# A change to a kernel

A Trainium2 kernel in raw Bass. Each change is traced through the code before it is run; then its result is given, and at the end why.

## The inputs

From the reference program:

~~~python
D_MODEL = 1024
BATCH = 1
SEQ = 512
DEPTH = 1
D_MIX = D_MODEL
D_RWKV = D_MIX // 2
D_S5 = D_MIX - D_RWKV
RWKV_HEAD = 64
N_RWKV_HEADS = D_RWKV // RWKV_HEAD
LORA_W = 64
LORA_A = 64
LORA_G = 128
S5_CH = 16
N_S5_GROUPS = D_S5 // S5_CH
S5_STATE = 64
D_FF = ((8 * D_MODEL // 3 + 255) // 256) * 256
D_SHIFT = 3 * D_RWKV + LORA_W + LORA_A + LORA_G
D_IN = D_SHIFT + D_S5
NORM_EPS = 1e-6
LNX_EPS = 64e-5
DT_MIN = 1e-3
DT_MAX = 1e-1
DEPTH_2 = 2
GROUP_WIDTH = D_MODEL // 2
D_MIX_2 = 3 * GROUP_WIDTH
BLOCK = 128
RMS_EPS = 1e-6
NEG_INF = -1e30
MLA_HEADS = 8
MLA_NOPE_DIM = 64
MLA_ROPE_DIM = 32
MLA_QK_DIM = MLA_NOPE_DIM + MLA_ROPE_DIM
MLA_V_DIM = 64
MLA_Q_LORA = 256
MLA_KV_LORA = 128
ROPE_THETA = 10000.0
CONV_DIM = GROUP_WIDTH
CONV_WIDTH = 3
SWA_HEADS = 8
SWA_KV_HEADS = 2
SWA_GROUP = SWA_HEADS // SWA_KV_HEADS
SWA_HEAD_DIM = 64
SWA_WINDOW = 128
IN_COLS = sum(IN_SPLITS)
_drawn_inputs = setup_inputs
def setup_inputs(seed=0):
    out = dict(first_inputs(seed))
    for name, value in second_inputs(seed + 1).items():
        if name != "x":
            out[name + "_2"] = value
    return out
def setup_inputs(seed=0):
    import zlib
    import numpy as np
    out = dict(_drawn_inputs(seed))
    spreads = {}
    factors = {'b_ada': 2.753,
     'rw_a0': 4.243,
     'rw_lnx_w': 3.896,
     'rw_lnx_b': 8.0,
     's5_a_re': 8.0,
     's5_b_glu': 8.0,
     'norm_g_2': 2.782,
     'mla_q_a_norm_2': 8.0,
     'mla_kv_a_norm_2': 8.0,
     'mla_q_norm_2': 8.0,
     'mla_k_norm_2': 8.0,
     'swa_q_norm_2': 8.0,
     'swa_k_norm_2': 8.0,
     'swa_sinks_2': 4.698}
    for name, (base, spread) in spreads.items():
        noise = np.random.default_rng([zlib.crc32(name.encode()), seed]).standard_normal(out[name].shape)
        drawn = base * np.exp(spread * noise) if base else spread * noise
        out[name] = __import__('jax').numpy.asarray(drawn.astype(out[name].dtype))
    for name, factor in factors.items():
        out[name] = (out[name] * factor).astype(out[name].dtype)
    return out
~~~

## The kernel

This version passes the check below. Parts that the changes do not touch are left out, as marked.

~~~python
import math
import numpy as np
import concourse.bass as bass
from concourse import mybir
from contextlib import ExitStack
F32 = mybir.dt.float32
F32R = mybir.dt.float32r
ALU = mybir.AluOpType
ACT = mybir.ActivationFunctionType
AX = mybir.AxisListType
T = 512
NT = 8
DFF_T = 22
RING = 4
EARLY = 16
UNITS = 234
SBUF = 229344
FIRST = [12, 13, 4, 5, 0, 8]
# ... lines 19 to 27 stand in the diff
DECAY = math.exp(-0.5)
PCOLS = {}
def _pcols():
    at = 0
# ... lines 32 to 42 left out
CC = {}
def _ccols():
    at = 0
    for name, n in [("ident", 128), ("ones", 128), ("blk", 128), ("caus", 128), ("scan", 512),
                    ("I64", 64), ("m2L", 64), ("m2U", 64), ("mSU", 64), ("mIU", 64), ("lvl", 320), ("k", 8)]:
# ... lines 48 to 53 left out
def constants():
# ... lines 55 to 68 left out
    put("mSU", a < b)
# ... lines 70 to 83 left out
    inv = np.power(np.float32(10000.0), -np.arange(half, dtype=np.float32) / half).astype(np.float32)
# ... lines 85 to 91 left out
    def inc(self, *events):
        self.n += self.step
        for event in events:
            self.at[event] = self.n
        return self.sem, self.step
SOFAR = "all that was signalled so far"
class Count:
    def then_inc(self, *a, **kw):
        return self
# ... lines 101 to 103 left out
class Plan:
    def __init__(self, nc, d, out):
        self.nc, self.d, self.out = nc, d, out
        self.signals, self.bank, self.order, self.tiles = {}, {}, [], {}
        self.whole = set()
    def s(self, name, step=1):
        if name not in self.signals:
            self.signals[name] = Signal(name, step)
        return self.signals[name]
# ... lines 113 to 141 left out
    def kc(self, i):
        s, _ = CC["k"]
        return self.cst[:, s + i:s + i + 1]
    def pc(self, name, i=0, n=1):
        s, _ = PCOLS[name]
# ... lines 147 to 155 left out
    def region(self, kb, *shape):
        n = int(np.prod(shape))
        s = int(kb * 256)
        assert s + n <= self.AF, (kb, shape, self.AF)
        a = self.ar[:, s:s + n]
        if len(shape) == 1:
            return a
        names = "abcdef"[:len(shape)]
        return a.rearrange(f"p ({' '.join(names)}) -> p {' '.join(names)}", **{x: y for x, y in zip(names[1:], shape[1:])})
# ... lines 165 to 187 left out
        self.P8R, self.P8I = R(127.125, 8, 16), R(127.625, 8, 16)
# ... lines 189 to 195 left out
        self.S = low.rearrange("p (r a) (g j) -> p r (a g) j", r=2, j=64)
# ... lines 197 to 208 left out
        self.M, self.LT, self.KA, self.KR, self.MT = (R(x, 4, 512) for x in (52, 60, 68, 76, 84))
# ... lines 210 to 215 left out
        self.ysp = [self.pair(28 + 4 * n + 56 * (n // 4), 30 + 4 * n + 56 * (n // 4)) for n in range(8)]
# ... lines 217 to 247 left out
class Engine:
    def __init__(self, k, e):
        self.k, self.e, self.passed, self.block, self.begun = k, e, {}, 0, set()
    def wait_ge(self, s, event):
        value = s.n if event is SOFAR else s.at[event] if s.sem is not None else s.at.get(event, 1)
        if self.passed.get(s.name, 0) < value:
            self.passed[s.name] = value
            self.e.wait_ge(s.sem, value)
# ... lines 256 to 262 left out
        for _ in range(n):
# ... lines 264 to 269 left out
        for _ in range(n):
# ... lines 271 to 287 left out
        for _ in range(n):
# ... lines 289 to 307 left out
class Tensor(Engine):
# ... lines 309 to 322 left out
        assert use not in self.taken
        self.taken.add(use)
        bank, emptied = self.free.pop(0)
        for s, event in emptied:
            self.wait_ge(s, event)
        self.k.bank[use] = bank
        return bank
    def give(self, use, *emptied):
        self.free.append((self.k.bank[use], emptied))
# ... lines 332 to 347 left out
    def dense(self, tile, keys, rhs, out, each=None, start=True, stop=True):
        n = len(keys)
        for i, (key, x) in enumerate(zip(keys, rhs)):
            w = self.weights(key)
            for s, event in each[i] if each else ():
                self.wait_ge(s, event)
            ins = self.mms(out, w, x, start and i == 0, stop and i == n - 1)
            self.used(ins, *([tile] if i == n - 1 else []))
# ... lines 356 to 382 left out
        self.play(PREP, z=self.in_proj(), p=self.prep(), m=self.s5_matrices(), s=s5)
        self.play(MIX, r=self.rwkv(), s=s5, a=self.ada_columns(), g=self.group_norm(), o=self.begin_outs())
# ... lines 385 to 471 left out
    def s5_matrices(self):
# ... lines 473 to 476 left out
        for b in (0, 1):
            ps = self.take(("ks", b))
            for i in range(4):
                for ri in range(2):
                    for q in range(4):
                        g = 16 * b + 4 * i + q
                        f, gp = slice(64 * (g % 2), 64 * (g % 2) + 64), g // 2
                        at = 256 * ri + 16 * gp
                        ins = self.mm(ps[32 * q:32 * q + 32, i * 128:i * 128 + 128], k.BBw[f, at:at + 32],
                                      k.W[f, ri, gp, 0:8, :].rearrange("p d c -> p (d c)"), ri == 0, ri == 1)
# ... lines 487 to 489 left out
        for g in range(0, 16, 2):
            ps = self.take(("vm", g))
            for gg in (g, g + 1):
                for ri in range(2):
                    o = ((gg - g) * 2 + ri) * 128
                    ins = self.tr(ps[:, o:o + 128], k.VT[:, gg, ri].rearrange("p d c -> p (d c)"))
# ... lines 496 to 499 left out
    def in_proj(self):
        k = self.k
        for n in U_TILES + Z_ORDER[6:]:
            ps = self.take(("in", n))
            self.dense(("in", n), [("in", n, r) for r in range(8)], k.Hs, ps[:, :])
            self.give(("in", n), (k.s("u"), n - 14) if n >= 14 else (k.s("z"), n))
            yield
    def s5_apply(self):
        k = self.k
        pe, act = k.s("s5_pe"), k.s("s5_act")
        yield
        yield
        for ri in range(2):
            for h in range(2):
                ps = self.take(("e", ri, h))
                self.wait_ge(k.s("ug", 16), 7)
                self.wait_ge(k.s("mat_act"), ("vm", 14))
                for g in range(16 * h, 16 * h + 16):
                    gp, par = g // 2, 64 * (g % 2)
                    ins = self.mm(ps[par:par + 64, (gp - 8 * h) * 64:(gp - 8 * h) * 64 + 64],
                                  k.VM[:, gp, ri, par:par + 64], k.UG[:, g, :], True, True)
# ... lines 521 to 537 stand in the diff
                        f, gp = slice(64 * par, 64 * par + 64), 8 * half + i
                        ins = self.mm(ps[par][:, i * 64 + 1:i * 64 + 64],
                                      k.W[f, ri, gp, 1:9, :].rearrange("p d c -> p (d c)"), k.S[f, ri, gp, 0:63], False, ri == 1)
            ins.then_inc(*pe.inc(("yg", half)))
# ... lines 542 to 547 left out
        for n in range(4):
            ps = self.take(("glu", n))
            each = [[(act, ("hi", r)), (k.s("s5_dve"), ("lo", r))] for r in range(4)]
            self.dense(("glu", n), [("glu", n, r) for r in range(4)], k.ZP, ps[:, :], each)
            self.give(("glu", n), (act, ("gate", n)))
            yield
        ps = self.take("s5norm")
        for n in range(4):
            self.wait_ge(act, ("sq", n))
# ... lines 557 to 562 stand in the diff
        pe, act, dve = k.s("prep_pe"), k.s("prep_act"), k.s("prep_dve")
        for half in range(2):
            ns = (2 * half, 2 * half + 1)
            for n in ns:
# ... lines 567 to 598 left out
    def quads(self, p, body):
        for n in range(4):
            for par in (0, 1):
                for hp in (0, 1):
                    ins = body(n, par, hp)
        return ins
    def grams(self):
        k = self.k
        pe, dve = k.s("gram_pe"), k.s("gram_dve")
# ... lines 608 to 612 left out
        for pp in range(2):
            for name, flip in (("m", 0), ("mt", 1)):
                ps = [self.take((name, pp, hp)) for hp in (0, 1)]
                for p in (2 * pp, 2 * pp + 1):
                    def gram(n, par, hp):
                        c, o, f = 2 * p + par, (p % 2) * 256 + n * 64, slice(64 * hp, 64 * hp + 64)
                        a, b = k.AR[f, n, c, 0, :], k.B[f, n, c * 64:c * 64 + 64]
                        at = 64 * (par ^ flip)
                        return self.mm(ps[hp][at:at + 64, o:o + 64], b if flip else a, a if flip else b, True, True)
                    ins = self.quads(p, gram)
                ins.then_inc(*pe.inc((name, pp)))
                for hp in (0, 1):
                    self.give((name, pp, hp), (dve, (name, pp, hp)))
            yield
        for p in range(4):
            for which in (0, 1):
                ps = [self.take(("g", p, hp, which)) for hp in (0, 1)]
                def gram(n, par, hp):
                    c, f = 2 * p + par, slice(64 * hp, 64 * hp + 64)
                    l = (k.KK[n][f, :] if which else k.B[f, n, :])[:, c * 64:c * 64 + 64]
                    return self.mm(ps[hp][64 * par:64 * par + 64, n * 128:n * 128 + 128], l,
# ... lines 634 to 640 stand in the diff
            yield
        pe, act = k.s("tok_pe"), k.s("tok_act")
        for p in range(4):
            ps = self.take(("a", p))
# ... lines 645 to 652 left out
        for p in range(4):
# ... lines 654 to 656 left out
            for h in range(8):
                for par in (0, 64):
                    r, o, hs = slice(par, par + 64), slice(64 - par, 128 - par), slice(h * 64, h * 64 + 64)
                    ins = self.mm(ps[o, hs], k.KA[r, p, hs], k.VTk[r, p, hs], True, True)
# ... lines 661 to 671 left out
    def inverse(self):
        k = self.k
        pe, act, dve, pool = k.s("inv_pe"), k.s("inv_act"), k.s("inv_dve"), k.s("inv_pool")
# ... lines 675 to 784 left out
    def begin_out(self, name, n, first, keys, each):
        k = self.k
        ps = self.take((name, n))
        self.dense(("begun", name, n), [(name, n, r) for r in keys], first, ps[:, :], each, stop=False)
    def group_norm(self):
        k = self.k
        pe, act, dve = k.s("gn_pe"), k.s("gn_act"), k.s("gn_dve")
# ... lines 792 to 809 left out
            ins = self.mm(ps[:, :], k.g2[:, n * 128:n * 128 + 128], k.ZB[:, 13, :], True, True)
            ins.then_inc(*pe.inc(("gate", n)))
            self.give(("g2", n), (dve, ("y", n)))
# ... lines 813 to 821 stand in the diff
        act, dve, pool = k.s("gn_act"), k.s("gn_dve"), k.s("gn_pool")
# ... lines 823 to 829 stand in the diff
                self.dense(("out", n), [("out", n, r) for r in range(8)], k.ysp, ps[:, :], each)
            self.give(("out", n), (k.s("x1"), n))
    def ffn(self):
# ... lines 833 to 835 left out
        for n in range(DFF_T):
            for name, s in (("gate", act), ("up", dve)):
                if n >= 2:
                    ps = self.take((name, n))
                    self.dense((name, n), [(name, n, r) for r in range(8)], k.Hs, ps[:, :])
                self.give((name, n), (s, (name, n)))
        each = [[(act, ("hi", r)), (pool, ("lo", r))] for r in range(DFF_T)]
        for n in range(8):
            ps = self.take(("down", n))
            self.dense(("down", n), [("down", n, r) for r in range(DFF_T)], k.FG, ps[:, :], each)
            self.give(("down", n), (k.s("x2"), n))
    def layer(self, l):
# ... lines 848 to 850 left out
        rest = self.dense_rest(l)
        self.weave((self.qk(l), 3), (self.some(rest, 4), 1))
        self.weave((self.heads(l), 1), (self.some(rest, 19), 1))
        self.weave((self.windows(l), 2), (rest, 1))
        act, dve, pool = k.s("y_act"), k.s("y_dve"), k.s("y_pool")
        each = [[(act, (l, "hi", r)), (pool if r % 2 else dve, (l, "lo", r))] for r in range(12)]
        o = f"o{l}"
        for n in range(8):
            if n < 4:
                self.dense((o, n), [(o, n, r) for r in range(4, 12)], k.Y[4:], k.bank[o, n][:, :], each[4:], start=False)
            else:
                ps = self.take((o, n))
                self.dense((o, n), [(o, n, r) for r in range(12)], k.Y, ps[:, :], each)
# ... lines 864 to 927 left out
    def heads(self, l):
# ... lines 929 to 956 left out
        def C(h):
# ... lines 958 to 965 left out
            ins.then_inc(*pe.inc((l, "pv", h)))
# ... lines 967 to 980 left out
        self.dense((self.name, n), [(self.name, n, r) for r in range(8)], k.Hs, ps[:, :])
        self.give((self.name, n), *emptied)
    def dense_rest(self, l):
# ... lines 984 to 1013 left out
        for _ in range(2):
# ... lines 1015 to 1031 left out
        each = [[(k.s("y_act"), (l, "hi", r)), (k.s("y_pool") if r % 2 else k.s("y_dve"), (l, "lo", r))] for r in range(4)]
# ... lines 1033 to 1098 left out
class Vector(Engine):
    def tt(self, out, a, b, op):
        return self.e.tensor_tensor(out=out, in0=a, in1=b, op=op)
# ... lines 1102 to 1107 left out
    def cp(self, out, a):
        return self.e.tensor_copy(out, a)
    def low(self, out, src, hi):
        return self.tt(out, src, hi.bitcast(F32), ALU.subtract)
    def unit(self, u):
        k = self.k
        hi, lo = k.wpair(u)
        self.wait_ge(k.s("w_hi"), u)
        if k.slot_before(u) is not None:
            self.wait_ge(k.s("dense"), ("unit", k.slot_before(u)))
# ... lines 1118 to 1123 left out
        for _ in range(14):
# ... lines 1125 to 1134 left out
        self.play(PREP, z=self.in_proj(tables), p=self.prep(), s=s5)
        self.play(MIX, r=self.rwkv(), s=s5, a=self.ada_columns(), g=self.group_norm(), o=self.begin_outs())
# ... lines 1137 to 1189 left out
    def diag(self, name, before, r):
# ... lines 1191 to 1193 left out
        self.wait_ge(k.s("norm_dve"), SOFAR)
# ... lines 1195 to 1277 left out
    def s5_tables(self):
# ... lines 1279 to 1281 left out
        PR, PI, P8R, P8I = k.PR, k.PI, k.P8R, k.P8I
        are, aim = k.pc("are", 0, 16), k.pc("aim", 0, 16)
        def V(out, a, b, op, *events):
            self.tt(out, a, b, op).then_inc(*tab.inc(*events))
        def S(out, a, s1, o1, s2=None, o2=None, *events):
# ... lines 1287 to 1293 left out
        self.wait_ge(tab, SOFAR)
        S(kf, xi, 1.0 / (2 * math.pi), ALU.mult, M, ALU.add)
        self.wait_ge(tab, SOFAR)
# ... lines 1297 to 1300 left out
        for c, x in ((c1, xi), (c2, r), (c3, r)):
            self.wait_ge(tab, SOFAR)
            F(r, kf, -c, x, ALU.mult, ALU.add)
        PIF = 3.14159250
        self.wait_ge(tab, SOFAR)
        S(cc, r, math.pi / 2, ALU.add)
        self.wait_ge(tab, SOFAR)
        S(t1, cc, math.pi, ALU.is_gt, -2 * math.pi, ALU.mult)
        self.wait_ge(tab, SOFAR)
        V(cc, cc, t1, ALU.add)
        self.wait_ge(tab, SOFAR)
# ... lines 1312 to 1322 left out
        self.wait_ge(tab, SOFAR)
        V(den, t1, t2, ALU.add)
        S(pr_, PR[:, :, 1], -1.0, ALU.add)
        self.wait_ge(tab, SOFAR)
# ... lines 1327 to 1331 left out
        self.wait_ge(tab, SOFAR)
        V(t1, t1, t2, ALU.add)
        V(t3, t3, t4, ALU.subtract)
        self.wait_ge(tab, SOFAR)
# ... lines 1336 to 1340 left out
        for lo, n in ((1, 1), (2, 2), (4, 4)):
            ar_, ai_ = bc(PR[:, :, lo], n), bc(PI[:, :, lo], n)
            br_, bi_ = PR[:, :, 1:1 + n], PI[:, :, 1:1 + n]
            self.wait_ge(tab, SOFAR)
            for i, (p, q_) in enumerate(((br_, ar_), (bi_, ai_), (br_, ai_), (bi_, ar_))):
                V(tm[:, i, :, 0:n], p, q_, ALU.mult)
            self.wait_ge(tab, SOFAR)
# ... lines 1348 to 1350 left out
        self.wait_ge(tab, SOFAR)
        self.cp(P8R[:, 0, :], PR[:, :, 8]).then_inc(*tab.inc())
        self.cp(P8I[:, 0, :], PI[:, :, 8]).then_inc(*tab.inc())
        tm2 = k.region(83, 4, 4, 16)
        for lo, n in ((1, 1), (2, 2), (4, 4)):
# ... lines 1356 to 1358 left out
            self.wait_ge(tab, SOFAR)
            for i, (p, q_) in enumerate(((br_, ar_), (bi_, ai_), (br_, ai_), (bi_, ar_))):
                V(tm2[:, i, 0:n, :], p, q_, ALU.mult)
            self.wait_ge(tab, SOFAR)
            V(P8R[:, lo:lo + n, :], tm2[:, 0, 0:n, :], tm2[:, 1, 0:n, :], ALU.subtract)
            V(P8I[:, lo:lo + n, :], tm2[:, 2, 0:n, :], tm2[:, 3, 0:n, :], ALU.add)
# ... lines 1365 to 1368 left out
        self.wait_ge(tab, SOFAR)
        S(k.NPI, PI, -1.0, ALU.mult)
        self.wait_ge(k.s("s5w", 16), 0)
        for ri, (x, y, op) in enumerate(((bre, bim, ALU.subtract), (bim, bre, ALU.add))):
            self.wait_ge(tab, SOFAR)
            V(BB[:, ri], bc(cr, 16), x, ALU.mult)
            V(t, bc(ci, 16), y, ALU.mult)
            self.wait_ge(tab, SOFAR)
            V(BB[:, ri], BB[:, ri], t, op)
        yield
        for dst, n, p0, p1, a, b, op in (
# ... lines 1380 to 1384 left out
            for g in range(0, 16, 4):
# ... lines 1386 to 1388 left out
                self.wait_ge(tab, SOFAR)
                V(dst[:, gs], powers(p0), weights(a), ALU.mult)
                V(t[:, gs], powers(p1), weights(b), ALU.mult)
                self.wait_ge(tab, SOFAR)
                V(dst[:, gs], dst[:, gs], t[:, gs], op, *(["end"] if p1 is PR and g == 12 else []))
# ... lines 1394 to 1404 left out
    def in_proj(self, tables):
        for n in U_TILES:
            self.blocks(8)
            for _ in range(2):
# ... lines 1409 to 1415 left out
    def s5_apply(self):
        k = self.k
        act, dve = k.s("s5_act"), k.s("s5_dve")
# ... lines 1419 to 1424 stand in the diff
            self.tt(out, a, b, op).then_inc(*dve.inc(*events))
        def step(dst, src, wr, wi, T1, T2, *events):
            V(T1, src, wr, ALU.mult)
            V(T2, src, wi, ALU.mult)
            self.wait_ge(dve, SOFAR)
            V(dst, dst, T1, ALU.add)
            self.wait_ge(dve, SOFAR)
            V(dst[:, 0], dst[:, 0], T2[:, 1], ALU.subtract)
            V(dst[:, 1], dst[:, 1], T2[:, 0], ALU.add, *events)
            self.wait_ge(dve, SOFAR)
        Sv = S.rearrange("p r g (b i) -> p r g b i", i=8)
        T = [k.region(129.75 + i, 2, 16, 8) for i in range(2)]
        power = lambda ap, n: ap.unsqueeze(1).unsqueeze(3).broadcast_to((128, 2, 16, n))
        for ri in range(2):
            for h in range(2):
                self.wait_ge(act, ("e", ri, h))
        for i in range(1, 8):
            step(Sv[:, :, :, :, i], Sv[:, :, :, :, i - 1], power(k.P8R[:, 0, :], 8), power(k.P8I[:, 0, :], 8), *T)
            yield
# ... lines 1444 to 1464 stand in the diff
        for n in range(4):
            self.stt(YS[:, n, :], k.U2[:, n].rearrange("p t j -> p (t j)"), k.pc("s5d", n), YS[:, n, :],
                     ALU.mult, ALU.add).then_inc(*dve.inc(("skip", n)))
# ... lines 1468 to 1472 left out
        yield
        for n in range(4):
            self.blocks(4)
# ... lines 1476 to 1481 stand in the diff
            self.stt(k.OS[:, n, :].rearrange("p (j t) -> p t j", t=8), k.OZ[:, n, :].rearrange("p (t j) -> p t j", t=8),
                     k.pc("gain", n), rr, ALU.mult, ALU.mult).then_inc(*dve.inc(("os", n)))
        yield
    def prep(self):
# ... lines 1486 to 1489 left out
        for half in range(2):
# ... lines 1491 to 1507 left out
            for n, (sg, as_, cs, gam, ig, y, q) in W:
                self.cp(k.GC[:, n, :], gam[:, :, 64]).then_inc(*dve.inc(("gc", n)))
# ... lines 1510 to 1536 left out
    def grams(self):
        k = self.k
        pe, dve = k.s("gram_pe"), k.s("gram_dve")
        yield
        for pp in range(2):
            for name, dst, m in (("m", k.M, "m2L"), ("mt", k.MT, "m2U")):
                mask = k.C(m).unsqueeze(1).unsqueeze(1).broadcast_to((128, 2, 4, 64))
                for hp in (0, 1):
                    self.wait_ge(pe, (name, pp))
                    part = dst[:, 2 * pp:2 * pp + 2, :].rearrange("p q (n a t) -> p q n a t", a=2, t=64)[:, :, :, hp, :]
                    self.tt(part, k.bank[name, pp, hp][:, :].rearrange("p (q n t) -> p q n t", q=2, t=64), mask,
                            ALU.mult).then_inc(*dve.inc((name, pp, hp)))
            yield
        mask = lambda name: k.C(name).unsqueeze(1).broadcast_to((128, 4, 64))
        for p in range(4):
            for which in (0, 1):
                for hp in (0, 1):
# ... lines 1554 to 1561 stand in the diff
            yield
        yield
        yield
    def inverse(self):
        k = self.k
        pe, dve = k.s("inv_pe"), k.s("inv_dve")
        before = k.s("gram_pool")
# ... lines 1569 to 1582 left out
    def steps(self):
        k = self.k
        pe, dve = k.s("step_pe"), k.s("step_dve")
        for p in range(4):
            self.wait_ge(pe, ("mw", p, 1))
            self.wait_ge(k.s("inv_pe"), ("t", 4, 3))
            self.cp(k.MW[:, p, 4:8].rearrange("p h a t -> p (h a t)"),
# ... lines 1590 to 1613 left out
    def group_norm(self):
        k = self.k
        pe, act, dve = k.s("gn_pe"), k.s("gn_act"), k.s("gn_dve")
# ... lines 1617 to 1631 left out
        for n in range(4):
            self.wait_ge(act, ("hi", n))
            self.low(k.ysp[n][1], y[n], k.ysp[n][0]).then_inc(*dve.inc(("lo", n)))
# ... lines 1635 to 1657 left out
    def layer(self, l):
        k = self.k
        self.latents(l)
        rest = self.dense_rest(l)
# ... lines 1662 to 1741 left out
    def heads(self, l):
# ... lines 1743 to 1746 left out
        def A(h):
            mx, nm, rs, rc = (S2[:, h % 2, i, :] for i in range(4))
            for q in (3, 2, 0, 1):
# ... lines 1750 to 1754 left out
                self.wait_ge(dve, (l, "mask", h, q))
# ... lines 1756 to 1760 left out
            self.e.reciprocal(rc, rs).then_inc(*dve.inc((l, "rc", h)))
        def B(h):
            for i, (at, n) in ((1, (512, 512)), (2, (1024, 256))):
                self.wait_ge(pe, (l, "pt", h, i))
                if h >= 2:
                    self.wait_ge(pe, (l, "pv", h - 2))
                self.cp(k.PT[h % 2][:, at:at + n], k.bank[l, "pt", h, i][:, 0:n]).then_inc(*dve.inc((l, "pt", h, i)))
        def C(h):
            r = slice(64 * (h % 2), 64 * (h % 2) + 64)
            g = k.G[r, h // 2, :]
            self.wait_ge(pe, (l, "pv", h))
            self.wait_ge(k.s("gate_act"), (l, "g", h // 2))
            self.tt(g, k.bank[l, "pv", h][r, :], g, ALU.mult).then_inc(*dve.inc((l, "y", h)))
# ... lines 1774 to 1783 left out
    def dense_rest(self, l):
# ... lines 1785 to 1796 left out
        for q in (0, 2):
            self.cp(k.WT_[:, q, 0:512], k.bank[l, "wq", q][:, :]).then_inc(*dve.inc((l, "wq", q)))
        self.wait_ge(D, (l, "wkv"))
        for j in range(2):
            v = k.bank[l, "wkv", j][:, :].rearrange("p (q w d) -> p q w d", q=2, w=2)
            self.cp(k.WT_[:, 2 * j:2 * j + 2, 512:640], v[:, :, 0, :]).then_inc(*dve.inc((l, "wk", j)))
        yield
        def gate(n):
            self.blocks(8)
            self.wait_ge(D, (name, 30 + n))
            self.cp(k.G[:, 8 + n, :], k.bank[name, 30 + n][:, :]).then_inc(*dve.inc((l, "g", 8 + n)))
        for n, _ in enumerate(self.window_norm(l)):
# ... lines 1809 to 1816 left out
        for j in range(4):
# ... lines 1818 to 1823 left out
            self.wait_ge(dve, SOFAR)
# ... lines 1825 to 1842 left out
    def window_norm(self, l):
        k = self.k
        act, dve = k.s("rest_act"), k.s("rest_dve")
        S = k.LST[:, 168:208].rearrange("p (q h) -> p q h", q=4)
# ... lines 1847 to 1860 left out
    def windows(self, l):
# ... lines 1862 to 1865 left out
        S = k.LST[:, 272:352].rearrange("p (b k h) -> p b k h", b=2, k=5)
        def A(n):
            Z, lo = k.ZZ[n % 2], 128 if n == 0 else 0
            mx, nm, rs, es, rc = (S[:, n % 2, i, :] for i in range(5))
# ... lines 1870 to 1888 left out
            self.tt(rc, rs, es, ALU.add).then_inc(*dve.inc((l, "sum", n)))
# ... lines 1890 to 1892 left out
        def B(n):
            if n == 0:
                return
            for g in range(2):
# ... lines 1897 to 1899 left out
                self.cp(k.WP[n % 2][:, g, 0, :], k.bank[l, "zt", n, g, 0][:, :]).then_inc(*dve.inc((l, "zt", n, g, 0)))
# ... lines 1901 to 1908 left out
class Scalar(Engine):
# ... lines 1910 to 1914 left out
    def cp(self, out, a):
        return self.e.activation(out, a, ACT.Copy)
    def unit(self, u):
        k = self.k
        hi, _ = k.wpair(u)
        self.wait_ge(k.landed(u), u)
        if k.slot_before(u) is not None:
            self.wait_ge(k.s("dense"), ("unit", k.slot_before(u)))
        if k.order[8 * u][0] == "glu":
            self.wait_ge(k.s("inv_pe"), ("p", 4, 3))
        self.cp(hi, k.wraw(u)).then_inc(*k.s("w_hi").inc(u))
# ... lines 1926 to 1930 left out
        for _ in self.s5_tables():
# ... lines 1932 to 1942 left out
        self.play(PREP, z=self.in_proj(), p=self.prep(), m=self.s5_matrices(), s=s5)
        self.play(MIX, r=self.rwkv(), s=s5, a=self.ada_columns(), g=self.group_norm(), o=self.begin_outs())
# ... lines 1945 to 2008 left out
    def norm_two_rows(self):
# ... lines 2010 to 2012 left out
        for r in range(8):
            self.wait_ge(k.s("norm_dve"), ("g", "x", r))
            self.cp(k.Hs[r][0], k.ntmp["f"][:, r % 2, :]).then_inc(*k.s("norm_act").inc(("g", "hi", r)))
            yield
    def ada_evict(self, g):
# ... lines 2018 to 2021 left out
        for h in (0, 1):
            self.cp(k.cols[g][:, h * 512:h * 512 + 512], k.bank["col", g, h][:, :]).then_inc(*k.s("ada_act").inc(("cols", g, h)))
    def ada_columns(self):
        self.wait_ge(self.k.s("dense"), ("in", 11))
# ... lines 2026 to 2044 left out
    def s5_matrices(self):
        k = self.k
        pe, act = k.s("mat_pe"), k.s("mat_act")
        for b in (0, 1):
            self.wait_ge(pe, ("ks", b))
            self.cp(k.KS[:, 4 * b:4 * b + 4, :].rearrange("p g d -> p (g d)"), k.bank["ks", b][:, :]).then_inc(*act.inc(("ks", b)))
        yield
        for g in range(0, 16, 2):
            self.wait_ge(pe, ("vm", g))
            self.cp(k.VM[:, g:g + 2].rearrange("p a b c -> p (a b c)"), k.bank["vm", g][:, :]).then_inc(*act.inc(("vm", g)))
            if g % 8 == 6:
                yield
    def shifted(self, n):
        k = self.k
        m = Z_ORDER.index(n)
        self.wait_ge(k.s("dense"), ("in", n))
# ... lines 2061 to 2066 left out
    def in_proj(self):
        k = self.k
        self.wait_ge(k.s("norm_dve"), ("h1", "x", 7))
        for n in range(4):
            self.blocks(8)
            self.wait_ge(k.s("dense"), ("in", 14 + n))
            self.cp(k.U[:, n], k.bank["in", 14 + n][:, :].rearrange("p (j t) -> p t j", t=8)).then_inc(*k.s("u").inc(n))
# ... lines 2074 to 2078 left out
    def s5_apply(self):
        k = self.k
        pe, act, dve = k.s("s5_pe"), k.s("s5_act"), k.s("s5_dve")
        yield
        yield
        for ri in range(2):
            for h in range(2):
                self.wait_ge(pe, ("e", ri, h))
                self.wait_ge(k.s("ud", 16), 0)
# ... lines 2088 to 2096 stand in the diff
                    k.bank["yg", q][:, :].rearrange("p (g j) -> p g j", g=8)).then_inc(*act.inc(("yg", q)))
            if q % 2:
                yield
        yield
# ... lines 2101 to 2103 left out
        for n in range(4):
            self.wait_ge(act, ("z", n))
            self.cp(k.ZP[n][0], k.Z[:, n, :]).then_inc(*act.inc(("hi", n)))
# ... lines 2107 to 2109 left out
        for n in range(4):
            self.blocks(4)
            self.wait_ge(k.s("dense"), ("glu", n))
# ... lines 2113 to 2124 left out
        for r in range(4, 8):
            self.wait_ge(dve, ("os", 3))
            self.cp(k.ysp[r][0], k.OS[:, r - 4, :]).then_inc(*k.s("gn_act").inc(("hi", r)))
        yield
    def gated_square(self, n):
        k = self.k
        self.wait_ge(k.s("s5_dve"), ("oz", n))
        if n >= 2:
            self.wait_ge(k.s("s5_pe"), ("sq", n - 2))
# ... lines 2134 to 2169 left out
    def rwkv(self):
        k = self.k
        pe, act = k.s("tok_pe"), k.s("tok_act")
        def token_major(name, p, dst):
            self.wait_ge(pe, (name, p))
            self.cp(dst, k.bank[name, p][:, :]).then_inc(*act.inc((name, p)))
        def heads(name, p, dst):
            self.wait_ge(pe, (name, p))
            self.cp(dst, k.bank[name, p][:, :].rearrange("p (h t) -> p h t", t=64)).then_inc(*act.inc((name, p)))
        self.wait_ge(k.s("dense"), ("in", 11))
        for p in range(4):
            token_major("v", p, k.VTk[:, p, :])
        yield
# ... lines 2183 to 2189 stand in the diff
            yield
        for p in range(4):
            heads("a", p, k.AX[:, 0, p])
        yield
# ... lines 2194 to 2196 left out
        pe, act = k.s("inv_pe"), k.s("inv_act")
        for l in range(5):
            for p in range(4):
                self.wait_ge(pe, ("p", l, p))
                self.cp(k.PP[:, p, :], k.bank["p", l, p][:, :]).then_inc(*act.inc(("p", l, p)))
# ... lines 2202 to 2205 left out
        for p in range(4):
            self.wait_ge(pe, ("mw", p, 0))
            self.wait_ge(k.s("inv_pe"), ("t", 4, 3))
            self.cp(k.MW[:, p, 0:4].rearrange("p h a t -> p (h a t)"),
# ... lines 2210 to 2214 left out
        for c in range(8):
            self.wait_ge(pe, ("y", c))
            self.cp(k.Y_[:, :, c * 64:c * 64 + 64],
# ... lines 2218 to 2223 left out
    def group_norm(self):
        k = self.k
        pe, act, dve = k.s("gn_pe"), k.s("gn_act"), k.s("gn_dve")
# ... lines 2227 to 2238 left out
        for n in range(4):
            self.wait_ge(dve, ("y", n))
            self.cp(k.ysp[n][0], k.Y_[:, n, :]).then_inc(*act.inc(("hi", n)))
        yield
    def ffn(self):
        k = self.k
        D, act, dve, pool = k.s("dense"), k.s("ffn_act"), k.s("ffn_dve"), k.s("ffn_pool")
        for n in range(DFF_T):
# ... lines 2247 to 2255 left out
            self.cp(k.FG[n][0], k.GT[n % 2]).then_inc(*act.inc(("hi", n)))
# ... lines 2257 to 2267 left out
    def layer(self, l):
        k = self.k
        self.latents(l)
        rest = self.dense_rest(l)
# ... lines 2272 to 2279 left out
    def out_split(self, l, m):
        k = self.k
        if m < 4:
            self.wait_ge(k.s("head_dve"), (l, "y", 2 * m + 1))
            self.wait_ge(k.s("head_pe"), (l, "pv", 7))
# ... lines 2285 to 2289 left out
        self.cp(k.Y[m][0], k.G[:, m, :]).then_inc(*k.s("y_act").inc((l, "hi", m)))
# ... lines 2291 to 2296 left out
    def latents(self, l):
# ... lines 2298 to 2308 left out
        self.cp(k.KRf, k.bank[name, 3][0:32, :]).then_inc(*act.inc((l, "rope")))
# ... lines 2310 to 2312 left out
        self.cp(k.KRt, k.bank[l, "ropet"][:, 0:128].rearrange("p (q d) -> p q d", q=4)).then_inc(*act.inc((l, "ropet")))
# ... lines 2314 to 2351 left out
    def heads(self, l):
# ... lines 2353 to 2356 left out
        def A(h):
            mx, nm, rs, rc = (S2[:, h % 2, i, :] for i in range(4))
# ... lines 2359 to 2361 left out
            for q in (3, 2, 0, 1):
                b, o = S_AT[q]
                n = 128 * (q + 1)
                self.af(k.PB[h % 2][:, P_AT[q]:P_AT[q] + n], k.bank[l, "s", h, b][:, o:o + n], ACT.Exp,
                        bias=nm[:, q:q + 1], scale=sc, acc=rs[:, q:q + 1]).then_inc(*act.inc((l, "exp", h, q)))
        def B(h):
            self.wait_ge(pe, (l, "pt", h, 0))
            if h >= 2:
                self.wait_ge(pe, (l, "pv", h - 2))
            self.cp(k.PT[h % 2][:, 0:512], k.bank[l, "pt", h, 0][:, :]).then_inc(*act.inc((l, "pt", h, 0)))
# ... lines 2372 to 2380 left out
    def dense_rest(self, l):
# ... lines 2382 to 2384 left out
        def copy(m, dst, event):
            self.wait_ge(D, (name, m))
            self.cp(dst, k.bank[name, m][:, :]).then_inc(*act.inc(event))
# ... lines 2388 to 2397 left out
        for q in (1, 3):
            self.wait_ge(D, (l, "wq"))
            self.cp(k.WT_[:, q, 0:512], k.bank[l, "wq", q][:, :]).then_inc(*act.inc((l, "wq", q)))
        for j in range(2):
            v = k.bank[l, "wkv", j][:, :].rearrange("p (q w d) -> p q w d", q=2, w=2)
            self.wait_ge(dve, (l, "wk", j))
            self.cp(k.SV[:, 2 * j:2 * j + 2, :], v[:, :, 1, :]).then_inc(*act.inc((l, "wv", j)))
        yield
        for part in self.window_norm(l):
# ... lines 2407 to 2432 left out
    def window_norm(self, l):
        k = self.k
        act, dve = k.s("rest_act"), k.s("rest_dve")
        S = k.LST[:, 168:208].rearrange("p (q h) -> p q h", q=4)
# ... lines 2437 to 2453 left out
    def windows(self, l):
        k = self.k
        pe, act, dve = k.s("win_pe"), k.s("win_act"), k.s("win_dve")
        S = k.LST[:, 272:352].rearrange("p (b k h) -> p b k h", b=2, k=5)
        def A(n):
            Z, lo = k.ZZ[n % 2], 128 if n == 0 else 0
            mx, nm, rs, es, rc = (S[:, n % 2, i, :] for i in range(5))
            yield
            self.wait_ge(dve, (l, "nm", n))
            for h in range(8):
                self.af(Z[:, h, lo:256], Z[:, h, lo:256], ACT.Exp, bias=nm[:, h:h + 1], acc=rs[:, h:h + 1]).then_inc(
# ... lines 2465 to 2468 left out
        def B(n):
            for g in range(2):
# ... lines 2471 to 2473 left out
                self.cp(k.WP[n % 2][:, g, 1, :], k.bank[l, "zt", n, g, 1][:, :]).then_inc(*act.inc((l, "zt", n, g, 1)))
        def C(n):
            self.wait_ge(pe, (l, "so", n))
            self.cp(k.SO[:, :, n * 128:n * 128 + 128],
# ... lines 2478 to 2487 left out
class Pool(Engine):
    def tt(self, out, a, b, op):
        return self.e.tensor_tensor(out=out, in0=a, in1=b, op=op)
# ... lines 2491 to 2494 left out
    def program(self):
# ... lines 2496 to 2504 left out
        self.play(PREP, s=s5)
        self.play(MIX, r=self.rwkv(), s=s5)
        for n in range(DFF_T):
            self.wait_ge(k.s("ffn_act"), ("hi", n))
            self.low(k.FG[n][1], k.GT[n % 2], k.FG[n][0]).then_inc(*k.s("ffn_pool").inc(("lo", n)))
        for l in range(2):
# ... lines 2511 to 2517 stand in the diff
            self.low(k.ysp[n][1], k.OS[:, n - 4, :], k.ysp[n][0]).then_inc(*k.s("gn_pool").inc(("lo", n)))
        yield
    def rwkv(self):
        k = self.k
        gram, gdve, inv = k.s("gram_pool"), k.s("gram_dve"), k.s("inv_pool")
        h8 = lambda ap: ap.rearrange("p (h t) -> p h t", t=64)
        mask = lambda ap: ap.unsqueeze(1).broadcast_to((128, 8, 64))
        level = lambda l: mask(k.C("lvl")[:, 64 * l:64 * l + 64])
        yield
        for pp in range(2):
            for p in (2 * pp, 2 * pp + 1):
                self.wait_ge(gdve, ("m", pp, 1))
                self.tt(h8(k.M[:, p, :]), h8(k.M[:, p, :]), mask(k.C("I64")), ALU.add).then_inc(*gram.inc(("m", -1, p)))
            for p in (2 * pp, 2 * pp + 1):
                self.wait_ge(gdve, ("mt", pp, 1))
                self.tt(h8(k.MT[:, p, :]), h8(k.MT[:, p, :]), mask(k.C("I64")), ALU.add).then_inc(*gram.inc(("t", -1, p)))
# ... lines 2534 to 2540 stand in the diff
        yield
        yield
        for l in range(5):
            for p in range(4):
                if l < 4:
                    self.wait_ge(k.s("inv_pe"), ("p", l, p))
                    self.tt(h8(k.LL[:, p, :]), h8(k.LT[:, p, :]), level(l + 1), ALU.mult).then_inc(*inv.inc(("l", l + 1, p)))
# ... lines 2548 to 2550 left out
        for _ in range(16):
            yield
    def layer(self, l):
# ... lines 2554 to 2557 left out
        if l:
            self.wait_ge(k.s("dense"), ("o0", 7))
        else:
            self.wait_ge(k.s("c2", 16), 0)
        for i, (tb, lo) in enumerate(((cs, 0), (cs, 16), (sn, 0), (sn, 16))):
# ... lines 2563 to 2570 left out
        rest = self.dense_rest(l)
        self.weave((self.qk(l), 3), (self.some(rest, 4), 1))
        self.weave((self.heads(l), 1), (self.some(rest, 19), 1))
        self.out_split(l, 1)
        self.out_split(l, 3)
        self.weave((self.windows(l), 2), (rest, 1))
# ... lines 2577 to 2626 left out
    def dense_rest(self, l):
        k = self.k
        dve, pool = k.s("rest_dve"), k.s("rest_pool")
        for _ in range(10):
            yield
        S = k.LST[:, 168:208].rearrange("p (q h) -> p q h", q=4)
# ... lines 2633 to 2651 left out
    def windows(self, l):
        k = self.k
        S = k.LST[:, 272:352].rearrange("p (b k h) -> p b k h", b=2, k=5)
# ... lines 2655 to 2667 left out
class Sync(Engine):
# ... lines 2669 to 2679 left out
    def program(self):
# ... lines 2681 to 2702 left out
        self.play(PREP, z=self.in_proj(), m=self.s5_matrices(), s=s5)
        self.wait_ge(k.s("prep_pe"), ("as", 3))
        self.e.dma_start(k.g2, d["small"][:, 1, :]).then_inc(*k.s("small", 16).inc(1))
        self.play(MIX, s=s5, a=self.ada_columns(), o=self.begin_outs())
# ... lines 2707 to 2712 left out
        self.wait_ge(k.s("dense"), ("up", 21))
# ... lines 2714 to 2718 left out
        self.wait_ge(k.s("dense"), ("down", 7))
# ... lines 2720 to 2722 left out
        for s in list(k.signals.values()):
            if s.step == 16:
                self.wait_ge(s, SOFAR)
# ... lines 2726 to 2742 left out
    def ada_columns(self):
        for _ in range(8):
            self.units(4)
            yield
    def s5_apply(self):
# ... lines 2748 to 2753 left out
        self.wait_ge(k.s("ud", 16), 0)
        for t in range(8):
            self.e.dma_start(k.UG[16 * t:16 * t + 16, :, :],
                             d["ud"][:, :, 7 - t, :].rearrange("g c j -> c g j")).then_inc(*k.s("ug", 16).inc(t))
# ... lines 2758 to 2772 stand in the diff
            self.e.dma_start(d["yd"][:, :, t, :].rearrange("g c j -> c g j"),
                             k.UG[16 * t:16 * t + 16, :, :]).then_inc(*k.s("yd", 16).inc(t))
        self.e.dma_start(k.U2.rearrange("p a t j -> p a (t j)"),
                         d["ud"].rearrange("(gt g) c t j -> (g c) gt (t j)", gt=4)).then_inc(*k.s("u2", 16).inc(0))
# ... lines 2777 to 2787 left out
    def layer(self, l):
# ... lines 2789 to 2806 left out
        if l == 0:
            self.wait_ge(k.s("dense"), ("o0", 7))
            self.e.dma_start(k.lw, d["lw"][1]).then_inc(*k.s("lw", 16).inc(1))
def _cols(a, n):
    return np.asarray(a, np.float32).reshape(n, 128).T
# ... lines 2812 to 2820 left out
def _weights(inp):
    W = {"ada": inp["w_ada"][0], "in": inp["w_in"][0], "glu": inp["s5_w_glu"][0], "out": inp["w_out"][0],
         "gate": inp["ffn_w_gate"][0], "up": inp["ffn_w_up"][0], "down": inp["ffn_w_down"][0]}
    for l in range(2):
        w = inp["w_in_2"][l]
        o = np.cumsum([0, 256, 128, 32, 512, 512, 512, 512, 512, 512, 128, 128, 512])
        part = [w[:, o[i]:o[i + 1]] for i in range(12)]
        rope = np.zeros((1024, 128), np.float32)
        rope[:, :32] = part[2]
        W[f"l{l}"] = np.concatenate([part[0], part[1], rope, part[3], part[4], part[5], part[6], part[7],
# ... lines 2831 to 2858 left out
        both = np.concatenate([f("mla_k_norm_2")[l][64:], f("mla_q_norm_2")[l][64:]])
# ... lines 2860 to 2877 left out
def _program(nc):
# ... lines 2879 to 2885 left out
    with ExitStack() as ctx:
# ... lines 2887 to 2896 left out
        def _(e):
            Tensor(k, e).program()
        @block.vector
        def _(e):
            Vector(k, e).program()
        @block.scalar
        def _(e):
            Scalar(k, e).program()
        @block.gpsimd
        def _(e):
            Pool(k, e).program()
        @block.sync
        def _(e):
# ... lines 2910 to 2927 left out
~~~

## The check

Each version is built for the chip and then run in the instruction-level simulator with its race detector on. The run must end, and the outputs must be finite and agree with the reference within bounds. A version can fail by a data race, a semaphore race, a deadlock, NaN or inf, wrong values, a read of memory that it has not written, or a refusal by the build. The simulator fills memory that was never written with NaN and refuses most reads of bytes that still belong to an earlier tile.

## Change 1, to the kernel above

~~~diff
--- before.py
+++ after.py
@@ -19,9 +19,9 @@
 Z_ORDER = FIRST + [1, 9, 6, 7, 2, 3, 10, 11]
 ADA = [(0, 1, 2, 3, 8, 9, 10, 11), (4, 5, 6, 7, 12, 13, 14, 15), *(tuple(range(n, n + 8)) for n in (16, 24, 32, 40))]
 U_TILES = [14, 15, 16, 17]
-PREP = "zpzzpz" + "smzpm" + "szpmzp" + "ssss" + "zps" + "zpss" + "zpss" + "zps" + "zps"
-MIX = ("rrsrrsrrsrrrsrarrra" + "rrrrrra" + "rrrrsrrsa" + "rrrrrrsa" + "rrrrrrrra" + "rrrsrrrra" + "rrrrrrr" + "rrrrarrrr"
-       + "ras" + "rs" * 6 + "r" + "gogoogo")
+PREP = "zpzzpz" + "smzpm" + "szpmzp" + "sssss" + "zps" + "zpss" + "zpss" + "zps" + "zps"
+MIX = ("rrrrarrrrarrrrr" + "rrrrrrrra" + "rrsrrsrrrra" + "rrsrrsrrrra" + "rrsrrsrrsrra" + "rrrrsrrsrra"
+       + "rrrrrsrsarsrs" + "rarsrrrsrsrsr" + "sgssgsg" + "oooo" + "s")
 S_AT = {3: (0, 0), 2: (1, 0), 0: (1, 384), 1: (2, 0)}
 P_AT = {3: 0, 2: 512, 0: 896, 1: 1024}
 T_AT = {0: 0, 1: 512, 3: 896, 2: 1024}
@@ -521,17 +521,18 @@
                 ins.then_inc(*pe.inc(("e", ri, h)))
                 self.give(("e", ri, h), (act, ("e", ri, h)))
                 yield
-        for _ in range(11):
+        for _ in range(1 + 7 + 7 + 2):
             yield
         for half in range(2):
             qs = (2 * half, 2 * half + 1)
             ps = [self.take(("yg", q)) for q in qs]
             self.wait_ge(k.s("tt", 16), 7)
-            self.wait_ge(k.s("s5_dve"), "states")
             for i in range(8):
                 for par in (0, 1):
                     g = 2 * (8 * half + i) + par
                     self.mm(ps[par][:, i * 64:i * 64 + 64], k.TT[:, g, :], k.UG[:, g, :], i == 0, False)
+            yield
+            self.wait_ge(k.s("s5_dve"), "states")
             for i in range(8):
                 for ri in range(2):
                     for par in (0, 1):
@@ -557,6 +558,7 @@
             ins = self.mm(ps[:, :], k.C("ones"), k.rtmp[:, n % 2, :], n == 0, n == 3)
             ins.then_inc(*pe.inc(("sq", n)))
         self.give("s5norm", (act, "ln"))
+        yield
         yield
     def prep(self):
         k = self.k
@@ -634,7 +636,8 @@
                                    k.AR[f, n, c, :, :].rearrange("p a t -> p (a t)"), True, True)
                 self.quads(p, gram).then_inc(*pe.inc(("g", p, which)))
                 for hp in (0, 1):
-                    self.give(("g", p, hp, which), (dve, ("g", p, hp, which)))
+                    self.give(("g", p, hp, which), (dve, ("g", p, hp, which)),
+                              *([] if which else [(k.s("gram_act"), ("l", p, hp))]))
             yield
             self.token_major("b", [k.B[:, n, :] for n in range(4)], [p])
             self.token_major("k", k.KK, [p])
@@ -813,9 +816,9 @@
         yield
     def begin_outs(self):
         k = self.k
-        late = [[(k.s("gn_act"), ("hi", r)), (k.s("gn_pool"), ("lo", r))] for r in range(4, 8)]
-        for n in range(4):
-            self.begin_out("out", n, k.ysp[4:], range(4, 8), late)
+        early = [[(k.s("gn_act"), ("hi", r)), (k.s("gn_dve"), ("lo", r))] for r in range(4)]
+        for n in range(4):
+            self.begin_out("out", n, k.ysp[:4], range(4), early)
             yield
     def out_one(self):
         k = self.k
@@ -823,7 +826,7 @@
         each = [[(act, ("hi", r)), (dve if r < 4 else pool, ("lo", r))] for r in range(8)]
         for n in range(8):
             if n < 4:
-                self.dense(("out", n), [("out", n, r) for r in range(4)], k.ysp[:4], k.bank["out", n][:, :], each[:4],
+                self.dense(("out", n), [("out", n, r) for r in range(4, 8)], k.ysp[4:], k.bank["out", n][:, :], each[4:],
                            start=False)
             else:
                 ps = self.take(("out", n))
@@ -1419,6 +1422,7 @@
         S = k.S
         yield
         yield
+        yield
         for _ in range(4):
             yield
         def V(out, a, b, op, *events):
@@ -1444,21 +1448,22 @@
         for b in range(1, 8):
             step(Sv[:, :, :, b, 7], Sv[:, :, :, b - 1, 7], k.P8R[:, 7, :].unsqueeze(1).broadcast_to((128, 2, 16)),
                  k.P8I[:, 7, :].unsqueeze(1).broadcast_to((128, 2, 16)), T[0][:, :, :, 0], T[1][:, :, :, 0])
-        yield
-        T = [k.region(110 + 3.125 * i, 16, 7, 7) for i in range(4)]
+            yield
+        T = [k.region(52 + 3.125 * i, 16, 7, 7) for i in range(2)]
         ends = [Sv[:, ri, :, 0:7, 7].unsqueeze(3).broadcast_to((128, 16, 7, 7)) for ri in (0, 1)]
         power = lambda ap: ap[:, 0:7, :].rearrange("p i g -> p g i").unsqueeze(2).broadcast_to((128, 16, 7, 7))
-        self.wait_ge(k.s("s5_pe"), ("e", 1, 1))
+        self.wait_ge(k.s("inv_pe"), ("p", 4, 3))
         for ri, op in ((0, ALU.subtract), (1, ALU.add)):
             rest = Sv[:, ri, :, 1:8, 0:7]
-            V(T[2 * ri], ends[ri], power(k.P8R), ALU.mult)
-            V(T[2 * ri + 1], ends[1 - ri], power(k.P8I), ALU.mult)
             self.wait_ge(dve, SOFAR)
-            V(rest, rest, T[2 * ri], ALU.add)
+            V(T[0], ends[ri], power(k.P8R), ALU.mult)
+            V(T[1], ends[1 - ri], power(k.P8I), ALU.mult)
             self.wait_ge(dve, SOFAR)
-            V(rest, rest, T[2 * ri + 1], op, *(["states"] if ri else []))
-            yield
-        for _ in range(4):
+            V(rest, rest, T[0], ALU.add)
+            self.wait_ge(dve, SOFAR)
+            V(rest, rest, T[1], op, *(["states"] if ri else []))
+            yield
+        for _ in range(4 + 1):
             yield
         YS, Z = k.YS, k.Z
         self.wait_ge(k.s("ys", 16), 0)
@@ -1476,6 +1481,7 @@
             self.wait_ge(act, ("gate", n))
             self.tt(k.OZ[:, n, :], Z[:, n, :], YS[:, n, :], ALU.mult).then_inc(*dve.inc(("oz", n)))
             yield
+        yield
         rr = k.rtmp[:, 2, :].rearrange("p (t j) -> p t j", t=8)
         self.wait_ge(act, "root")
         for n in range(4):
@@ -1554,8 +1560,8 @@
                     self.wait_ge(pe, ("g", p, which))
                     pv = k.bank["g", p, hp, which][:, :].rearrange("p (n a t) -> p n a t", a=2, t=64)
                     part = lambda z: z[:, p, :].rearrange("p (n a t) -> p n a t", a=2, t=64)[:, :, hp, :]
-                    self.tt(part(k.KA if which else k.LT), pv[:, :, 0, :], mask("mSU"), ALU.mult).then_inc(
-                        *dve.inc(("l", p, hp, which)))
+                    if which:
+                        self.tt(part(k.KA), pv[:, :, 0, :], mask("mSU"), ALU.mult).then_inc(*dve.inc(("l", p, hp, which)))
                     r = part(k.KR) if which else k.BB2[:, p, hp:8:2, 1, :]
                     self.tt(r, pv[:, :, 1, :], mask("mIU"), ALU.mult).then_inc(*dve.inc(("g", p, hp, which)))
             yield
@@ -2088,9 +2094,11 @@
                 self.cp(k.S[:, ri, 8 * h:8 * h + 8, :].rearrange("p a j -> p (a j)"),
                         k.bank["e", ri, h][:, :]).then_inc(*act.inc(("e", ri, h)))
                 yield
-        for _ in range(11):
+        for _ in range(1 + 7 + 7 + 2):
             yield
         for q in range(4):
+            if q % 2 == 0:
+                yield
             g0 = 16 * (q // 2) + q % 2
             self.wait_ge(pe, ("yg", q // 2))
             self.cp(k.UG[:, g0:g0 + 15:2, :],
@@ -2183,7 +2191,13 @@
         yield
         yield
         self.wait_ge(k.s("prep_dve"), ("bv", 3))
+        gram = k.s("gram_act")
         for p in range(4):
+            for hp in (0, 1):
+                self.wait_ge(k.s("gram_dve"), ("g", p, hp, 0))
+                self.cp(k.LT[:, p, :].rearrange("p (n a t) -> p n a t", a=2, t=64)[:, :, hp, :],
+                        k.bank["g", p, hp, 0][:, :].rearrange("p (n a t) -> p n a t", a=2, t=64)[:, :, 0, :]).then_inc(
+                    *gram.inc(("l", p, hp)))
             yield
             heads("b", p, k.BB2[:, p, :, 0, :])
             token_major("k", p, k.KTk[:, p, :])
@@ -2511,7 +2525,7 @@
             self.layer(l)
     def s5_apply(self):
         k = self.k
-        for _ in range(2 + 4 + 11 + 2 + 2 + 1 + 4 + 1):
+        for _ in range(2 + 4 + 1 + 7 + 7 + 2 + 4 + 2 + 1 + 4 + 1):
             yield
         for n in range(4, 8):
             self.wait_ge(k.s("gn_act"), ("hi", n))
@@ -2534,7 +2548,7 @@
             yield
         self.wait_ge(k.s("dense"), ("in", 11))
         for p in range(4):
-            self.wait_ge(gdve, ("l", p, 1, 0))
+            self.wait_ge(k.s("gram_act"), ("l", p, 1))
             self.tt(h8(k.LL[:, p, :]), h8(k.LT[:, p, :]), level(0), ALU.mult).then_inc(*inv.inc(("l", 0, p)))
             yield
             yield
@@ -2758,15 +2772,13 @@
         yield
         for _ in range(4):
             yield
-        for _ in range(10):
-            yield
         self.wait_ge(k.s("kpad", 16), "k")
-        self.wait_ge(k.s("s5_dve"), "states")
+        self.wait_ge(k.s("s5_pe"), ("e", 1, 1))
         for t in range(8):
             self.e.dma_start(k.TT[16 * t:16 * t + 16, :, :],
                              d["kpad"][:, :, 16 * t:16 * t + 128].rearrange("g c n -> c g n")).then_inc(*k.s("tt", 16).inc(t))
         yield
-        for _ in range(2):
+        for _ in range(7 + 7 + 2 + 4):
             yield
         self.wait_ge(k.s("s5_act"), ("yg", 3))
         for t in range(8):
~~~

### Trace

1. The hunks in order.
 - PREP and MIX: interleaving strings for every engine.
 - Tensor `s5_apply`: 11 idle steps become 17, and a yield splits each "yg" half before the "states" wait. One more yield comes after s5norm.
 - Tensor `grams`: banks ("g",p,hp,0) are also freed by `gram_act`.
 - `begin_outs` and `out_one`: the first four output tiles begin with ysp[0:4] and finish with ysp[4:].
 - Vector `s5_apply`: more yields, one per b step, and two temporaries at 52 KB instead of four at 110 KB, behind `inv_pe ("p",4,3)`.
 - Vector `grams`: the LT write is dropped.
 - Scalar: LT is copied unmasked. Yields move there, in Pool and in Sync.
 - Pool: the first LL waits on `gram_act`.
 - Sync: the TT load waits for `("e",1,1)`.

2. Do the strings still drive each generator fully?
 - r, old: 13+6+6+6+8+7+7+8+1+6+1 = 69. New: 13+8+8+8+8+8+8+8 = 69.
 - a is 9 in both; g is 3 and o is 4 in both.
 - s, old: 13 in PREP and 15 in MIX, 28. New: 14+22 = 36.
 - Pool, old: 27 yields before the last segment, 28 in all. New: 2+4+1+7+7+2+4+2+1+4+1 = 35, then one, 36. This matches.

3. Do the other engines gain the same eight?
 - Scalar: 17-11 = 6, plus yields at q=0 and q=2, 8.
 - Sync: it loses 10 and gains 20-2 = 18, 8.
 - Tensor: 6+2 = 8 before glu, and one trailing yield with nothing behind it.
 - Vector before its gate loop: +1, +7-1, +1 = +8. One more after the gates puts the OS work one segment later.
 - If the Vector gates lined up with Scalar's before (22 yields), OS had 26 yields before it. It now has 35, so it runs in segment 36, the last.
 - The Scalar hi for 4..7 and the Pool lo sit in segment 36 too, on other engines, waiting on `("os",3)` and `("hi",n)`. No work falls off the end.

4. Can the "states" chain close a cycle? MIX s8 is segment 22, reached at r=13+8+8+8+8+4 = 49.
 - Pool has 1+2+8+2 = 13 r yields before the levels and 16 after them, so the five levels take 40, eight each. Level 4 begins at r segment 46.
 - Four p products fill 46 to 49 if they come first, so `("p",4,3)` is issued on Tensor before Vector waits for it after r=49. The order inside a level is in left-out lines.
 - Tensor waits for "states" in segment 25 (s11, r=59). Vector makes it in segment 23 (s9, r=51). No cycle shows.

5. Temporaries at 52 KB: each is 16·7·7 = 784 floats, 3.0625 KB, so 52..55.0625 and 55.125..58.1875. Both lie inside M (52..60) and below LT (60).
 - Does anything still read M? The p product is the last to need M if the t product uses PP and MT. Those lines are left out.
 - Within the printed step, ri=1 begins with `self.wait_ge(dve, SOFAR)`. T[0] and T[1] are therefore not rewritten before the two adds have read them. The two adds into `rest` are separated by a wait as well.

6. Could glu weight slots share those bytes? Scalar's unit waits for the same `("p",4,3)`. Scalar reaches glu only after copying "yg", whose Tensor producer waited on "states"; a slot over M would still be ordered behind the temporaries unless splitting runs ahead.

7. TT load: it used to wait for "states", and now for the last e matmul. The old temporaries at 110..122.5 waited for `("e",1,1)` themselves, so they overlay something e reads, such as VM. With them gone, the e wait protects VM. TT's own address is left out. P8R at 127.125 must lie outside TT; 16 KB starting at or below 111 would satisfy that.
 - Tensor still waits for all eight loads: `self.wait_ge(k.s("tt", 16), 7)`.

8. LT path. Vector increments `("g",p,hp,0)` on its read of the bank, Scalar waits for it, then reads the same bank. So no two engines read that bank together. The bank returns with both events listed. Completion increments ride on the instructions themselves.
 - Vector has two yields per p: the hunk covers lines 1554 to 1561, ending in a yield, and another follows. That gives 4+2p, as on Tensor and Scalar. An `a` at r=4 or r=8 therefore does not land between a producer and a Vector that ran ahead.
 - Pool waits for `("l",p,1)`. hp=0 was issued earlier on the in-order Scalar queue and counts on the same semaphore.

9. Does the missing mSU mask change values? The printed users of LT multiply it by a `lvl` mask into LL: `level(0)` and `level(l + 1)`. A level mask selecting strict off-diagonal blocks on the causal side zeroes what mSU zeroed. The constant's body is left out.
 - Could unmasked entries be infinite, making 0·inf? With a log decay of at most exp(-0.5)=0.607 per step over 64 steps, the exponent is near 39, about 1e17. That is finite in fp32.

10. Output halves. First matmuls use keys 0..3 with `gn_dve` lo, with start and without stop. The later call uses keys 4..7, ysp[4:], `each[4:]`, `start=False`. Every product appears once. Bits set in those four banks survive because the banks stay taken. The final `s` on Tensor holds no matmul, and the s5norm matmuls are in segment 35, before "oooo". Four held banks do not starve that step.
 - Begun tiles need hi and lo of 0..3 from the g steps, all before "oooo" on each engine.

11. "yg" split: two banks are held from s10 (r=58) to s11 (r=59), with r work between. The start flag belongs to those banks alone, so interleaved matmuls elsewhere do not clear their bits. Whether eight banks suffice for the `r` step there depends on left-out lines.

12. Lifetimes. P8R (127.125) and the temporaries at 129.75 now live until r=51 and r=43; S, UG and W live until about r=61. The s5 steps also interleave with group_norm, which may share `rtmp`. No printed rwkv address covers P8R or the temporaries at 129.75: M to MT span 52..92, and ysp spans 28..44 and 100..116. The remaining addresses are left out.

13. Weighing: yield counts, the states chain, the bank handover and the accumulation split all agree. The riskiest new access is Vector's write over M, closed by `self.wait_ge(k.s("inv_pe"), ("p", 4, 3))`. Next come the longer lifetimes, where a hidden overlap would be a race. The forecast is a pass, with a data race as the main alternative.

Verdict before the run: it passes the check (chance of passing: 68 in 100).

### Result

The version passed the check. It also gave the right result on a Trainium2 chip.

## Why change 1 passed

A near version failed with a data race:

~~~text
PsumBankConflict: PSUM bank conflict (core 0): Activation READ(b0) and the earlier DVE READ(b0) both use PSUM bank 0, partitions 0-31, and nothing orders them: the earlier instruction is DVE instruction #272 and engine Activation is only synchronized with DVE instructions through #265.
Prior Instruction I-9478 : DVE TensorTensor wait:S[s_gram_pe]>=5 out=[dt.float32@arena_59_set+33920:[[37952, 128], [256, 4], [1, 64]]] in=[dt.float32@b0_set+64:[[512, 128], [128, 4], [1, 64]], dt.float32@cst_49_set+1280:[[1672, 128], [0, 4], [1, 64]]] op=AluOpType.mult  update:S[s_gram_dve]++1
[cut]
~~~

From that version to this one:

~~~diff
--- before.py
+++ after.py
@@ -2194,6 +2194,6 @@
         gram = k.s("gram_act")
         for p in range(4):
-            self.wait_ge(k.s("gram_pe"), ("g", p, 0))
             for hp in (0, 1):
+                self.wait_ge(k.s("gram_dve"), ("g", p, hp, 0))
                 self.cp(k.LT[:, p, :].rearrange("p (n a t) -> p n a t", a=2, t=64)[:, :, hp, :],
                         k.bank["g", p, hp, 0][:, :].rearrange("p (n a t) -> p n a t", a=2, t=64)[:, :, 0, :]).then_inc(
~~~

The place where the near version broke is the new split reading of banks ("g", p, hp, 0). Vector reads the `pv[:, :, 1, :]` half under `mIU`, and Scalar now copies the `[:, :, 0, :]` half into LT. The columns are disjoint, but the bank and partitions are the same. The Trainium skill's PSUM page says that two engines reading one bank and quadrant at once collide, reads against reads included.

`self.wait_ge(k.s("gram_dve"), ("g", p, hp, 0))` orders the two. Vector increments that event on its own read of the bank, its only read there now that the LT multiply is gone and the KA multiply runs only under `if which`.

The near version waited for `gram_pe` instead. That proves the matmuls are done and says nothing about Vector's read. Its message names exactly this: a DVE TensorTensor reading `b0_set+64`, waiting `S[s_gram_pe]>=5` (m and mt for two pp, then the first g, so p=0), against an Activation read of b0 ordered with DVE only through #265, before #272.

Two further lines complete the handover. `give` lists both `gram_dve` and `gram_act`, so Tensor refills the bank after both readers. Pool waits for `("l", p, 1)` before reading LT.

The trace in hindsight. The forecast was right. Step 8 decided it: Vector's read increments, Scalar waits for it, and the bank returns with both events. The near run confirms that this wait is needed. Step 13 ranked the write over M as riskiest instead; no run shown leaves out its wait, so none shows whether that wait is needed.



Steps resting on left-out lines or a guess: 3 (where the gates stood before), 4 and 5 (order of the inverse products, last use of M), 6 (weight slots), 7 (address of TT, what the e wait protects), 9 (the `lvl` masks), 11 (bank count), 12 (remaining addresses). The pass shows no fault from these in the simulator on this build, and the chip run gave right values.

To carry over. When a second engine takes over part of the reading of a PSUM bank and quadrant, check that one reader waits for the other's completion, not only for the matmul, even when the columns are disjoint. Check too that the bank is freed only after both readers.
